# A change to a kernel

A Trainium2 kernel in raw Bass. Each change is traced through the code before it is run; then its result is given, and at the end why.

## The inputs

From the reference program:

~~~python
D_MODEL = 1024
BATCH = 1
SEQ = 512
DEPTH = 1
A_HEADS = 8
A_KV_HEADS = 2
A_HEAD_DIM = 64
WINDOW = 128
BLOCK = 128
N_BUCKETS = 32
MAX_DISTANCE = 128
B_HEADS = 4
B_KEY_DIM = 64
B_VAL_DIM = 128
B_RANK = 16
GATE_TAU = 16.0
CHUNK = 64
N_GROUPS = 4
EXPERTS_PER_GROUP = 8
TOP_K = 2
D_EXPERT = 256
EPS = 1e-6
NEG_INF = -1e30
IN_SPLITS = (
    A_HEADS * A_HEAD_DIM,
    A_KV_HEADS * A_HEAD_DIM,
    A_KV_HEADS * A_HEAD_DIM,
    B_HEADS * B_KEY_DIM,
    B_HEADS * B_KEY_DIM,
    B_HEADS * B_VAL_DIM,
    B_HEADS * B_VAL_DIM,
    B_RANK,
    D_MODEL,
    D_MODEL,
)
IN_WIDTH = sum(IN_SPLITS)
kernel_name = "hybrid_swa_gla_hier_moe_encoder"
_drawn_inputs = setup_inputs
def setup_inputs(seed: int = 0) -> dict:
    key = jax.random.key(seed)
    ks = jax.random.split(key, 22)
    f32 = jnp.float32
    def nrm(k, shape, scale):
        return jax.random.normal(k, shape, f32) * scale
    bk = B_HEADS * B_KEY_DIM
    return {
        "x": nrm(ks[0], (BATCH, SEQ, D_MODEL), 1.0),
        "w_in": nrm(ks[1], (DEPTH, D_MODEL, IN_WIDTH), D_MODEL ** -0.5),
        "rel_bias": nrm(ks[2], (N_BUCKETS, A_HEADS), 0.5),
        "attn_sink": nrm(ks[3], (DEPTH, A_HEADS), 0.5),
        "gla_wr_fwd": nrm(ks[4], (DEPTH, B_RANK, bk), B_RANK ** -0.5),
        "gla_br_fwd": nrm(ks[5], (DEPTH, bk), 0.1),
        "gla_wr_bwd": nrm(ks[6], (DEPTH, B_RANK, bk), B_RANK ** -0.5),
        "gla_br_bwd": nrm(ks[7], (DEPTH, bk), 0.1),
        "gla_norm": 1.0 + nrm(ks[8], (DEPTH, B_VAL_DIM), 0.01),
        "w_branch_a": nrm(ks[9], (DEPTH, A_HEADS * A_HEAD_DIM, D_MODEL), (A_HEADS * A_HEAD_DIM) ** -0.5),
        "w_branch_b": nrm(ks[10], (DEPTH, B_HEADS * B_VAL_DIM, D_MODEL), (B_HEADS * B_VAL_DIM) ** -0.5),
        "w_out": nrm(ks[11], (DEPTH, D_MODEL, D_MODEL), D_MODEL ** -0.5),
        "norm_mix": 1.0 + nrm(ks[12], (DEPTH, D_MODEL), 0.01),
        "norm_ffn": 1.0 + nrm(ks[13], (DEPTH, D_MODEL), 0.01),
        "router_group_w": nrm(ks[14], (DEPTH, D_MODEL, N_GROUPS), D_MODEL ** -0.5),
        "router_group_b": nrm(ks[15], (DEPTH, N_GROUPS), 0.01),
        "router_expert_w": nrm(ks[16], (DEPTH, D_MODEL, N_GROUPS * EXPERTS_PER_GROUP), D_MODEL ** -0.5),
        "router_expert_b": nrm(ks[17], (DEPTH, N_GROUPS * EXPERTS_PER_GROUP), 0.01),
        "expert_w_gate": nrm(ks[18], (DEPTH, N_GROUPS, EXPERTS_PER_GROUP, D_MODEL, D_EXPERT), D_MODEL ** -0.5),
        "expert_w_up": nrm(ks[19], (DEPTH, N_GROUPS, EXPERTS_PER_GROUP, D_MODEL, D_EXPERT), D_MODEL ** -0.5),
        "expert_w_down": nrm(ks[20], (DEPTH, N_GROUPS, EXPERTS_PER_GROUP, D_EXPERT, D_MODEL), D_EXPERT ** -0.5),
        "norm_final": 1.0 + nrm(ks[21], (D_MODEL,), 0.01),
    }
def setup_inputs(seed=0):
    import zlib
    import numpy as np
    out = dict(_drawn_inputs(seed))
    spreads = {}
    factors = {'attn_sink': 28.272,
     'gla_br_bwd': 2.861,
     'gla_norm': 17.917,
     'router_group_b': 44.267,
     'router_expert_b': 14.642,
     'norm_final': 30.056,
     'rel_bias': 2.855,
     'norm_ffn': 4.923}
    for name, (base, spread) in spreads.items():
        noise = np.random.default_rng([zlib.crc32(name.encode()), seed]).standard_normal(out[name].shape)
        drawn = base * np.exp(spread * noise) if base else spread * noise
        out[name] = __import__('jax').numpy.asarray(drawn.astype(out[name].dtype))
    for name, factor in factors.items():
        out[name] = (out[name] * factor).astype(out[name].dtype)
    return out
~~~

## The kernel

This version passes the check below. Parts that the changes do not touch are left out, as marked.

~~~python
import math
from contextlib import ExitStack
import numpy as np
import concourse.bass as bass
from concourse import mybir
F32 = mybir.dt.float32
F32R = mybir.dt.float32r
BF16 = mybir.dt.bfloat16
I32 = mybir.dt.int32
U32 = mybir.dt.uint32
ALU = mybir.AluOpType
ACT = mybir.ActivationFunctionType
AX = mybir.AxisListType.X
P = 128
SEQ = 512
D = 1024
NT = SEQ // P
KC = D // P
# ... lines 19 to 23 left out
GH, GK, GV, RANK = 4, 64, 128, 16
HALF = P // 2
TAU = 16.0
NG, NE = 4, 8
EXPERTS = NG * NE
FE = 256
# ... lines 30 to 35 left out
BG_AT = BV_AT + GH * GV
R_AT = BG_AT + GH * GV
NGRP = 4
GW = TOKW // NGRP
GATE_A, GATE_B = TOK0 + TOKW, TOK0 + TOKW + D
SLOTS = 64
PAIRS = EXPERTS // 2
LAST = PAIRS - 2
# ... lines 44 to 46 left out
CONST = {}
# ... lines 48 to 50 left out
    CONST[_name] = (_at, _at + _w)
    _at += _w
CONST_W = _at
IDENT = CONST["ident"][0]
# ... lines 55 to 89 left out
def hybrid_encoder(nc, x, w_in, rel_bias, attn_sink, wr_f, br_f, wr_b, br_b, gla_norm, w_a, w_b, w_out,
# ... lines 91 to 93 left out
    z_dram = nc.dram_tensor("expert_rows", (2 * SEQ, D), F32).ap()
    v_dram = nc.dram_tensor("bias_by_distance", (HEADS, 512), F32).ap()
    ctx = ExitStack()
    with ctx:
        def sb(name, shape, dt=F32):
            return ctx.enter_context(nc.sbuf_tensor(name, shape, dt))
        def sem(name):
            return ctx.enter_context(nc.semaphore(name))
        def place_at(at, name, width, dt=F32):
            with ExitStack() as gap:
# ... lines 104 to 112 stand in the diff
        gcol = sb("gcol", [P, KC])
        row_norms = sb("row_norms", [P, 6, NT])
        ss, rstd, ss2, rstd2, ss3, rstd3 = (row_norms[:, i_, :] for i_ in range(6))
        softmax = sb("softmax", [P, 4, 2])
        mx, nmx, den, esk = (softmax[:, i_, :] for i_ in range(4))
        dec = sb("dec", [P, GH, 2 * NT])
        between = sb("between", [P, GH, NT - 1])
        oss, ors = sb("oss", [P, NT, GH]), sb("ors", [P, NT, GH])
        half = sb("half", [P, GH])
        lg = sb("lg", [P, NT, NG + EXPERTS])
# ... lines 123 to 136 left out
        WSLOT = 2 * (3 * D * FE) // P
        PART = WSLOT // 6
        XH, XL = 0, KC * 512
        YA = XL + KC * 512
# ... lines 141 to 165 left out
        JOBW = KC * GW
# ... lines 167 to 191 left out
        MG = at_
        mg = v3(place_at(at_, "merged", KC * 512), 512)
        at_ += KC * 512
        YB = at_
# ... lines 196 to 225 left out
        turned_lg = place_at(YA + 2 * WSLOT + D, "turned_logits", SEQ)
        BOTH = HALF + NG + EXPERTS
        LT_BANK = {0: 0, 2: 2, 3: 4}
        both_halves = place_at(YA + 2 * WSLOT + D + SEQ, "both_halves", NG + EXPERTS)
        slot01 = place_at(YA, "slots01", 2 * WSLOT)
        slot2a, slot2b = place_at(MG, "slot2a", 2 * PART), place_at(RING2, "slot2b", 5 * PART)
        slot2c, slot2d = place_at(YA + 2 * WSLOT, "slot2c", PART), place_at(XL + 2 * D, "slot2d", PART)
        slot2e = place_at(2 * D, "slot2e", PART)
        assert YA + 2 * WSLOT + PART <= MG
        assert RING2 + 4 * PART >= END_ALL
# ... lines 236 to 245 stand in the diff
                      [(n_, 1), (n_, 2), (n_ + 1, 0)] if n_ + 1 < PAIRS else [(n_, 1), (n_, 2)])
# ... lines 247 to 260 stand in the diff
        h_silu, h_sb = place_at(SMALL, "h_silu", FE)[:, :], place_at(SMALL + FE, "h_sb", FE)[:, :]
        hT = v3(place_at(SMALL + 2 * FE, "hT", 2 * P), P)
        zt = place_at(YA + WSLOT, "zt", NT * 2 * D)[:, :].rearrange("p (t w n) -> p t w n", t=NT, w=2)
        gfin = place_at(YA + WSLOT + NT * 2 * D, "gfin", D)[:, :]
        junk3 = place_at(YA + WSLOT + NT * 2 * D + D, "squares3", D)
        ylast = [[place_at(MG + (2 * i_ + j_) * D, f"ylast{i_}{j_}", D, F32R)[:, :] for j_ in range(2)] for i_ in range(2)]
        spare = YA + WSLOT + NT * 2 * D + 2 * D
        owner = v3(place_at(spare, "owner", 2 * SEQ, F32R), SEQ)
        two_rows = place_at(spare + 2 * SEQ, "two_rows", P // 2)[:, :]
        assert spare + 2 * SEQ + P // 2 <= YA + 2 * WSLOT
# ... lines 271 to 275 left out
        TABLE, WEIGHTS = slice(256, 384), slice(384, 512)
# ... lines 277 to 299 left out
        m_in = [[s[f"{m}{k}"] for m in ("gate_in", "up_in", "down_in")] for k in range(4)]
# ... lines 301 to 311 left out
        def job_view(w, J):
            n = {"q": 256, "k": P, "tok": GW}[jobs[J][0]]
            at = (J % 2) * JOBW
# ... lines 315 to 337 left out
        def unit_used(eng, u):
            kind, side, j = units[u]
            if kind == "gate":
                eng.wait_ge(s["gate_done"], KC * side + j + 1)
            elif kind == "branch":
# ... lines 343 to 353 stand in the diff
        block = ctx.enter_context(nc.Block())
        def key_blocks(b):
            return list(range(max(0, b - 1), min(NT, b + 2)))
# ... lines 357 to 359 left out
        TOK_HALVES = {i: k for k, i in enumerate(i for i in range(NI - 1) if i not in QUIET)}
        assert len(TOK_HALVES) == 6 * NT
# ... lines 362 to 364 left out
        FB, TB, SCB = (5, 6), (4, 0), (7, 1)
# ... lines 366 to 376 left out
        def _(sp):
            def small_loads():
                wr_v = wr[0:RANK, :].rearrange("r (h d k) -> r d h k", h=GH, d=2)
                br_v = wr[RANK:RANK + 1, :].rearrange("r (h d k) -> r d h k", h=GH, d=2)
                small = [(wr_v[:, 0], wr_f.rearrange("r (h k) -> r h k", h=GH)),
                         (wr_v[:, 1], wr_b.rearrange("r (h k) -> r h k", h=GH)),
# ... lines 383 to 389 stand in the diff
                         (rb[:, NG:], re_b.partition_broadcast(P))]
                for dst, src in small:
                    sp.dma_start(dst, src).then_inc(s["small_in"], 16)
            for t in range(NT):
                sp.dma_start(x_in[:, t, :], x[t * P:(t + 1) * P, :]).then_inc(s[f"rows_in{t}"], 16)
                if t == 0:
                    sp.dma_start(K["ident"], c_mat[:, IDENT:IDENT + P]).then_inc(s["ident_in"], 16)
            for k in range(2 * len(jobs)):
# ... lines 398 to 400 left out
                if k == RAWS:
# ... lines 402 to 404 left out
                    sp.dma_start(cst[:, IDENT + P:], c_mat[:, IDENT + P:]).then_inc(s["const_in"], 16)
                    sp.dma_start(cst[:, 0:IDENT], c_mat[:, 0:IDENT]).then_inc(s["const_in"], 16)
# ... lines 407 to 413 left out
                else:
                    at = K0 if what[0] == "k" else TOK0 + GW * what[1]
                    n = P if what[0] == "k" else GW
                    sp.dma_start(dst, w_rows[:, cs, at:at + n]).then_inc(raw1_in[k % RAWS], 16)
            def load_unit(u):
# ... lines 419 to 422 left out
                if kind == "gate":
                    at = (GATE_A, GATE_B)[side] + P * j
                    sp.dma_start(dst.rearrange("p (c n) -> p c n", c=KC), w_rows[:, :, at:at + P]).then_inc(to, 16)
# ... lines 426 to 431 left out
                        sp.dma_start(d4[kv * DH:(kv + 1) * DH, :, :], rows.rearrange("(g d) n -> d g n", d=DH)).then_inc(to, 16)
                else:
                    sp.dma_start(dst.rearrange("p (c n) -> p c n", c=4),
# ... lines 435 to 441 stand in the diff
                    for e in range(2):
                        sp.dma_start(ring[EXTRA[2 * m + e]], (g_rows, u_rows, d_rows)[m][:, bass.ds(2 * pair + e, 1), :].rearrange(
                            "p e n -> p (e n)")).then_inc(m_in[1][m], 16)
# ... lines 445 to 451 stand in the diff
            for u in range(2):
                load_unit(u)
            for i in range(ZERO_PIECES):
# ... lines 455 to 458 left out
            load_part(6)
# ... lines 460 to 462 left out
            sp.wait_ge(s["br_done"], KC)
            sp.dma_start(gffn, norm_ffn.partition_broadcast(P)).then_inc(s["gain_in"], 16)
            for u in range(FREE, len(units)):
# ... lines 466 to 481 stand in the diff
            sp.wait_ge(s["lo_done"], HALVES + len(units))
            load_part(18)
            store_rows(0)
# ... lines 485 to 487 left out
            for t in range(2, NT):
                load_part(16 + t - 2)
                store_rows(t)
            sp.wait_ge(s["rl_done"], 4)
            load_part(21)
            sp.wait_ge(s["rl_done"], 6)
            load_part(19)
# ... lines 495 to 500 stand in the diff
                sp.wait_ge(s["g_done"], h + 1)
                for e in range(2):
                    load_half(R + e, h)
# ... lines 504 to 509 stand in the diff
            with sp.If(again > 0):
                used(2, LAST - 1)
                done = sp.alloc_register("sp_pairs_done")
                sp.reg_mov(done, 0)
                with sp.Fori(0, ROUNDS - 1) as r:
                    with sp.Fori(0, PAIRS) as j:
                        act_ = sp.value_load(acti[0:1, bass.ds(PAIRS * r + j, 1)], min_val=0, max_val=1)
                        with sp.If(act_ > 0):
                            n = LAST + sp.snap(done, min_val=0, max_val=P)
                            load_extra(j, lambda m: used(m, n - 1))
                            sp.reg_add(done, done, 1)
            sp.wait_ge(s["moe_done"], 1)
            for t in range(NT):
                rows = z_dram[2 * P * t:2 * P * (t + 1), :].rearrange("(p w) n -> p w n", w=2)
# ... lines 524 to 529 stand in the diff
            for t in range(NT):
                sp.wait_ge(s["f_last"], t + 1)
                sp.dma_start(out[t * P:(t + 1) * P, :], x2[:, t, :]).then_inc(s["out_done"], 16)
            sp.wait_ge(s["out_done"], 16 * NT)
        @block.gpsimd
        def _(pool):
# ... lines 536 to 539 left out
            def inverse_root(dst, sums, n):
                nc.gpsimd.tensor_scalar(dst, sums, 1.0 / n, EPS, ALU.mult, ALU.add).then_inc(s["mean_done"], 1)
# ... lines 542 to 544 left out
            for t in range(NT):
                pool.wait_ge(s["ssA_done"], t + 1)
                inverse_root(rstd[:, t:t + 1], ss[:, t:t + 1], D).then_inc(s["rstd_done"], 1)
# ... lines 548 to 561 left out
            for b in range(NT):
                pool.wait_ge(s["o_sq"], b + 1)
                inverse_root(ors[:, b, :], oss[:, b, :], GV).then_inc(s["rstd_done"], 1)
            for t in range(NT):
                pool.wait_ge(s["ssA_done"], NT + t + 1)
                inverse_root(rstd2[:, t:t + 1], ss2[:, t:t + 1], D).then_inc(s["rstd_done"], 1)
# ... lines 568 to 598 left out
            for n in range(LAST):
                if n + 2 < PAIRS - 1:
                    gather(n + 2, n + 2, n % 2, True)
                else:
                    pool.wait_ge(s["dn_done"], 2 * (LAST - 1))
                    nc.gpsimd.memset(xg_last, 0.0).then_inc(s["xg_zero"], 1)
# ... lines 605 to 607 left out
            for k in range(2):
                pool.wait_ge(s[f"scattered{k}"], 16 * (LAST // 2))
            again = pool.value_load(acti[0:1, (ROUNDS - 1) * PAIRS:(ROUNDS - 1) * PAIRS + 1], min_val=0, max_val=1)
            with pool.If(again > 0):
# ... lines 612 to 615 left out
                with pool.Fori(0, ROUNDS - 1) as r:
                    with pool.Fori(0, PAIRS) as j:
                        act_ = pool.value_load(acti[0:1, bass.ds(PAIRS * r + j, 1)], min_val=0, max_val=1)
                        with pool.If(act_ > 0):
# ... lines 620 to 625 left out
                            pool.wait_ge(s["scattered1"], 16 * dv + 16 * (LAST // 2 + 1))
# ... lines 627 to 636 left out
        def _(pe):
# ... lines 638 to 642 left out
            def product(out_, stat, mov, first, last):
                for q_, (a_, b_) in enumerate(THREE):
                    ins_ = mm(out_, stat[a_], mov[b_], start=first and q_ == 0, stop=last and q_ == 2)
# ... lines 646 to 730 left out
            def gate_or_branch(u, cs=range(KC)):
# ... lines 732 to 737 left out
                if kind == "gate":
# ... lines 739 to 741 left out
                    for c in cs:
                        ws = [w[:, u % 2, c * P:(c + 1) * P] for w in (wh2, wl2)]
                        ins_ = product(bank[FB[j % 2]][:, :], ws, (xh[:, c, :], xl[:, c, :]), c == 0, c == KC - 1)
                    if KC - 1 in cs:
                        ins_.then_inc(s["gate_done"], 1)
                else:
# ... lines 748 to 750 left out
                    for o in (o for o in range(2) if 4 * o in cs):
                        pe.wait_ge(s["sig_done"], KC * side + 2 * j + o + 1)
                        for c in range(4):
                            ws = [w[:, u % 2, c * 256 + o * P:c * 256 + (o + 1) * P] for w in (wh2, wl2)]
                            ins_ = product(bank[FB[o]][:, :], ws, [y_[:, c, :] for y_ in ys], c == 0, c == 3)
                        ins_.then_inc(s["br_done"], 1)
            def turn_r():
                pe.wait_ge(s["mx_done"], NI)
                pe.wait_ge(s["tok_out"], NGRP * NT)
                for b in range(NT):
                    ins_ = tr(bank[0][0:RANK, b * P:(b + 1) * P], tok[:, b, R_AT:R_AT + RANK])
                ins_.then_inc(s["rt_done"], 1)
# ... lines 763 to 781 left out
            def whole_decay(b):
                pe.wait_ge(s["la_done"], NT + 2)
                for h in range(GH):
                    at = (h * NT + b) * 2
                    ins_ = mm(bank[TB[1]][:, at:at + 2], la[:, b, h * P:(h + 1) * P], K["ind"], start=True, stop=True)
                ins_.then_inc(s["dk_done"], 1)
# ... lines 788 to 830 left out
            def outputs(b):
# ... lines 832 to 839 left out
                for h in range(GH):
                    cols = slice(h * GV, (h + 1) * GV)
                    mm(o[:, cols], S_all[:, b, h * P:(h + 1) * P], tok[:, b, BV_AT + h * GV:BV_AT + (h + 1) * GV],
                       start=True, stop=False, skip_group_check=True)
                    ins = mm(o[:, cols], qdT[:, h, b * P:(b + 1) * P], st[:, b, cols], start=False, stop=True,
                             skip_group_check=True)
# ... lines 846 to 909 left out
            def route(t0, t1):
# ... lines 911 to 913 left out
                for c in range(KC):
                    at = (c % 2) * HALF
# ... lines 916 to 947 left out
            for u in range(NT):
                ins = mm(bank[4][0:1, P:P + EXPERTS], onesb[:, 0:1], selb[:, u, :], start=(u == 0), stop=(u == NT - 1),
                         skip_group_check=True)
# ... lines 951 to 953 left out
            for k in range(2 * NT):
                pe.wait_ge(s["hot_done"], k + 1)
                ins = mm(bank[3][:, TABLE][:, 0:PAIRS], hot[:, k, :], by_pair[:, k, :], start=(k == 0), stop=(k == 2 * NT - 1),
                         skip_group_check=True)
            ins.then_inc(s["first_done"], 1)
            keep_busy(17)
            def slot_weights():
                pe.wait_ge(s["hTs_done"], 1)
                pe.wait_ge(s["hot_done"], 2 * NT + 1)
                for k in range(2 * NT):
                    ins_ = mm(bank[3][:, WEIGHTS][:, 0:PAIRS], hot[:, k, :].bitcast(F32), by_weight[:, k, :], start=(k == 0),
                              stop=(k == 2 * NT - 1), skip_group_check=True)
                ins_.then_inc(s["ws_done"], 1)
            def later_tables():
                pe.wait_ge(s["hot_done"], 6 * NT + 1)
                for k in range(2 * NT):
                    ins_ = mm(bank[3][:, TABLE], hot2[:, k, :], tokens_at[:, k, :], start=(k == 0), stop=(k == 2 * NT - 1),
                              skip_group_check=True)
                ins_.then_inc(s["first_done"], 1)
                pe.wait_ge(s["hot_done"], 8 * NT + 1)
                for k in range(2 * NT):
                    ins_ = mm(bank[3][:, WEIGHTS], hot2[:, k, :].bitcast(F32), weights_at[:, k, :], start=(k == 0),
                              stop=(k == 2 * NT - 1), skip_group_check=True)
                ins_.then_inc(s["ws_done"], 1)
            def turn_x(n, k, loads):
                pe.wait_ge(s[f"gathered{k}"], 16 * loads)
                xv = xg[k].rearrange("p (q c) -> p c q", c=KC)
                for c in range(KC):
                    ins = tr(bank[c // 4][:, (c % 4) * P:(c % 4 + 1) * P], xv[:, c, :])
# ... lines 983 to 989 stand in the diff
                        pe.wait_ge(s["xgt_outA"], n + 1)
                    if m == 0 and c == KC // 2:
# ... lines 992 to 998 stand in the diff
                pe.wait_ge(s["h_done"], n + 1)
                hv = h_sb.rearrange("p (q j) -> p j q", j=2)
                for j in range(2):
# ... lines 1002 to 1008 stand in the diff
                pe.wait_ge(s["y_outD"], n + 1)
                for f in range(2):
# ... lines 1011 to 1017 stand in the diff
            turn_x(0, 0, 1)
            gate_or_up(0, 0, *weights_of(0), halved=True)
            for n in range(LAST):
                gate_or_up(n, 1, *weights_of(n))
                if n + 1 < LAST:
                    turn_x(n + 1, (n + 1) % 2, (n + 1) // 2 + 1)
                turn_h(n)
                if n + 1 < LAST:
# ... lines 1026 to 1047 left out
            def last_turn(i):
                k = (LAST + i) % 2
                pe.wait_ge(s[f"gathered{k}"], 16 * ((LAST + i) // 2 + 1))
                xv = (xg_in, xg_last)[i].rearrange("p (q c) -> p c q", c=KC)
                for c in range(KC):
                    ins = tr(bank[c // 4][:, (c % 4) * P:(c % 4 + 1) * P], xv[:, c, :])
                    if c % 4 == 3:
# ... lines 1055 to 1067 stand in the diff
                pe.wait_ge(s["lh_done"], i + 1)
                hv = h_sb.rearrange("p (q j) -> p j q", j=2)
                for j in range(2):
                    ins = tr(bank[3][:, j * P:(j + 1) * P], hv[:, j, :])
# ... lines 1072 to 1085 stand in the diff
                for q_ in range(2):
                    ins = mm(bank[at][:, :], owner[:, i, tt * P:(tt + 1) * P],
                             ylast[i][q_][:, f * 512:(f + 1) * 512], start=(first and q_ == 0), stop=(q_ == 1), skip_group_check=True)
                return ins
            def rows_to_tokens(tt, f, at):
                for h in range(2):
                    ins = mm(bank[at][h * P // 2:(h + 1) * P // 2, :], two_rows, zt[:, tt, h, f * 512:(f + 1) * 512],
                             start=False, stop=True, skip_group_check=True)
# ... lines 1094 to 1133 left out
        def _(act):
            A = nc.scalar.activation
# ... lines 1136 to 1148 left out
            def split_high(k):
                J = k // 2
# ... lines 1151 to 1155 left out
                for raw, h, _ in half_pieces(k):
                    ins_ = A(h, raw, ACT.Copy)
                ins_.then_inc(s["hi_done"], 1)
# ... lines 1159 to 1225 left out
            def rT_evac():
                act.wait_ge(s["rt_done"], 1)
                act.wait_ge(s["s_zero"], 4)
                for at in (0, 64):
                    A(rT[at:at + RANK, :], bank[0][0:RANK, :], ACT.Copy).then_inc(s["lr_hi"], 1)
            def wr_high():
                act.wait_ge(s["s_zero"], 1)
                for at in (0, 32):
                    A(wr3[at:at + RANK + 1, :], wr, ACT.Copy).then_inc(s["lr_hi"], 1)
# ... lines 1235 to 1284 left out
            def silu_gate():
                act.wait_ge(s["tok_out"], NGRP * NT)
                g_all = tok[:, :, BG_AT:BG_AT + GH * GV]
                A(g_all, g_all, ACT.Silu).then_inc(s["silu_done"], 1)
            def squares(b):
                act.wait_ge(s["o_done"], b + 1)
                for h in range(GH):
                    ins_ = A(la[:, b, h * GV:(h + 1) * GV], bank[TB[b % 2]][:, h * GV:(h + 1) * GV], ACT.Square,
                             accum_out=oss[:, b, h:h + 1])
                ins_.then_inc(s["o_sq"], 1)
# ... lines 1295 to 1333 left out
            def row_squares(t):
                act.wait_ge(s["x2_done"], 2 * (t + 1))
# ... lines 1336 to 1360 left out
            def silu(n):
                act.wait_ge(s["u2_done"], n + 1)
                A(h_silu, bank[2][:, 0:FE], ACT.Silu).then_inc(s["silu2_done"], 1)
            def y_evac(n, k, waits, weight):
                act.wait_ge(s["dn_done"], 2 * n + 1)
                if waits is not None:
# ... lines 1367 to 1396 left out
            def last_x(i):
                act.wait_ge(s["lx_done"], 2 * i + 1)
                A(xgT[:, 0:4, :], bank[0][:, :].rearrange("p (c n) -> p c n", c=4), ACT.Copy).then_inc(s["lx_out"], 1)
            def last_silu(i):
                act.wait_ge(s["lu_last"], i + 1)
                A(h_silu, bank[2][:, 0:FE], ACT.Silu).then_inc(s["lsilu_done"], 1)
# ... lines 1403 to 1413 left out
            for t in range(NT):
# ... lines 1415 to 1421 left out
                A(rstd3[:, t:t + 1], ss3[:, t:t + 1], ACT.Copy, scale=1.0 / D, bias=EPS).then_inc(s["ssA_done"], 1)
        @block.vector
        def _(dve):
# ... lines 1425 to 1434 left out
            def scaled(t):
                dve.wait_ge(s["rstd_done"], t + 1)
                V.tensor_scalar(x_in[:, t, :], x_in[:, t, :], rstd[:, t:t + 1], None, ALU.mult).then_inc(s["xn_done"], 1)
            for t in range(NT):
                scaled(t)
            def split_low(k):
                dve.wait_ge(s["hi_done"], k + 1)
                for raw, h, l in half_pieces(k):
                    ins_ = V.tensor_tensor(l, raw, h.bitcast(F32), ALU.subtract)
                ins_.then_inc(s["lo_done"], 1)
            split_low(0)
            dve.wait_ge(s["gcol_done"], 1)
            for c in range(KC):
# ... lines 1448 to 1450 left out
                V.scalar_tensor_tensor(out=xl[:, c, :], in0=bank[c][:, :], scalar=gcol[:, c:c + 1],
                                       in1=xh[:, c, :].bitcast(F32), op0=ALU.mult, op1=ALU.subtract).then_inc(s["xl_done"], 1)
# ... lines 1453 to 1480 left out
            V.tensor_copy(beforeb[:], K["before"]).then_inc(s["cb_done"], 1)
# ... lines 1482 to 1484 left out
            def maxima(i):
                b, h = items[i]
                kb = key_blocks(b)
                n, at = P * len(kb), P * (kb[0] - b + 1)
# ... lines 1489 to 1499 left out
                V.tensor_scalar(nmx[:, i % 2:i % 2 + 1], mx[:, i % 2:i % 2 + 1], -1.0, None, ALU.mult).then_inc(s["nmx_done"], 1)
            def normalise(i):
# ... lines 1502 to 1506 left out
                V.tensor_scalar(p_sb[:, j, 0:n], p_sb[:, j, 0:n], den[:, j:j + 1], None, ALU.mult).then_inc(s["norm_done"], 1)
# ... lines 1508 to 1511 left out
            def split_low_piece(k, part):
# ... lines 1513 to 1515 left out
                for raw, h, l in half_pieces(k):
                    ins_ = V.tensor_tensor(l[:, cs], raw[:, cs], h[:, cs].bitcast(F32), ALU.subtract)
                if part == 1:
                    ins_.then_inc(s["lo_done"], 1)
# ... lines 1520 to 1578 left out
            def u_evac(b):
# ... lines 1580 to 1582 left out
                for rows, n in ((slice(0, GK), b + 1), (slice(GK, P), b - 1)):
                    if 0 <= n < NT:
                        ins_ = V.tensor_tensor(st[rows, n, :].rearrange("p (h n) -> p h n", h=GH),
                                               bank[2 + b % 2][rows, :].rearrange("p (h n) -> p h n", h=GH),
                                               bc(between[rows, :, min(b, n)], GV), ALU.mult)
                ins_.then_inc(s["u_out"], 1)
                dve.wait_ge(s["u_out"], b + 1)
            def state_forward(k):
                for h in range(GH):
                    cols = slice(h * GV, (h + 1) * GV)
                    ins_ = V.scalar_tensor_tensor(out=st[0:GK, k + 1, cols], in0=st[0:GK, k, cols],
# ... lines 1594 to 1596 left out
            def state_backward(n):
                for h in range(GH):
                    cols = slice(h * GV, (h + 1) * GV)
                    ins_ = V.scalar_tensor_tensor(out=st[GK:P, n - 1, cols], in0=st[GK:P, n, cols],
                                                  scalar=between[GK:P, h, n - 1:n], in1=st[GK:P, n - 1, cols],
                                                  op0=ALU.mult, op1=ALU.add)
                link(ins_)
                if n == 1:
                    dve.sem_inc(s["st_done"], 1)
            def gate_weights():
# ... lines 1607 to 1613 stand in the diff
            def normed_gla(b):
                dve.wait_ge(s["rstd_done"], NT + b + 1)
                if b >= 2:
                    dve.wait_ge(s["yt_done"], b - 1)
                for h in range(GH):
                    cols = slice(h * GV, (h + 1) * GV)
                    ins_ = V.scalar_tensor_tensor(out=e12[:, b % 2, cols], in0=bank[TB[b % 2]][:, cols],
                                                  scalar=ors[:, b, h:h + 1], in1=tok[:, b, BG_AT + h * GV:BG_AT + (h + 1) * GV],
                                                  op0=ALU.mult, op1=ALU.mult)
                ins_.then_inc(s["yt_in"], 1)
# ... lines 1624 to 1627 left out
            def merge(side, jj):
                for j in (2 * jj, 2 * jj + 1):
# ... lines 1630 to 1633 left out
                    V.tensor_tensor(gated, gated, bank[FB[j % 2]][:, :], ALU.mult).then_inc(s["mul_done"], 1)
# ... lines 1635 to 1675 left out
            def residual(t):
                if t == 0:
                    dve.wait_ge(s["res_in"], 16 * NT)
                for n in range(2):
                    k = 2 * t + n
                    dve.wait_ge(s["wo_done"], k + 1)
                    cols = slice(n * 512, (n + 1) * 512)
                    V.tensor_tensor(x2[:, t, cols] if t < NT - 1 else bank[k][:, :], x2[:, t, cols], bank[k][:, :], ALU.add
                                    ).then_inc(s["x2_done"], 1)
            def normed(t):
# ... lines 1686 to 1688 left out
                V.scalar_tensor_tensor(out=hn_st[:, t, :], in0=rows_of(t), scalar=rstd2[:, t:t + 1], in1=gffn,
                                       op0=ALU.mult, op1=ALU.mult).then_inc(s["hn_done"], 1)
# ... lines 1691 to 1744 left out
            V.tensor_tensor(shifted, g_lg, bc(gmax, NG), ALU.subtract).then_inc(s["rexp_in"], 1)
# ... lines 1746 to 1796 left out
            def later_tables():
                later = slice(PAIRS, P)
# ... lines 1799 to 1805 left out
                for k in range(2 * NT):
                    V.tensor_scalar(tokens_at[:, k, :], K["iota"], pf[:, 1, k:k + 1], K["tokval"][:, k:k + 1],
                                    ALU.is_equal, ALU.mult).then_inc(s["hot_done"], 1)
                dve.wait_ge(s["first_done"], 2)
                V.tensor_scalar(ztab[:, later], bank[3][:, TABLE][:, later], float(NOWHERE), None, ALU.add).then_inc(s["tabs_done"], 1)
                dve.wait_ge(s["tabs_done"], 2)
                V.tensor_scalar(gtab[:, later], ztab[:, later], 1, None, ALU.logical_shift_right).then_inc(s["tabs_done"], 1)
                for k in range(2 * NT):
                    V.tensor_scalar(weights_at[:, k, :], K["iota"], pf[:, 1, k:k + 1],
                                    wts[:, k // NT, k % NT:k % NT + 1], ALU.is_equal, ALU.mult).then_inc(s["hot_done"], 1)
                dve.wait_ge(s["ws_done"], 2)
                V.tensor_copy(wtab[:, later], bank[3][:, WEIGHTS][:, later]).then_inc(s["ws_out"], 1)
# ... lines 1818 to 1821 left out
            def hidden(n):
                dve.wait_ge(s["silu2_done"], n + 1)
                V.tensor_tensor(h_sb, h_silu, bank[2][:, FE:2 * FE], ALU.mult).then_inc(s["h_done"], 1)
# ... lines 1825 to 1827 left out
            def y_evac(n, k, waits, weight):
                dve.wait_ge(s["dn_done"], 2 * n + 2)
                if waits is not None:
                    dve.wait_ge(s[f"scattered{k}"], 16 * waits)
                V.tensor_scalar(y_sb[:, 512:1024], bank[5][:, :], weight, None, ALU.mult).then_inc(s["y_outD"], 1)
# ... lines 1833 to 1853 left out
            V.tensor_tensor(by_weight, by_weight, bc(wts[:].rearrange("p w t -> p (w t)"), PAIRS), ALU.mult).then_inc(s["hot_done"], 1)
# ... lines 1855 to 1884 left out
            def last_x(i):
                dve.wait_ge(s["lx_done"], 2 * i + 2)
# ... lines 1887 to 1891 left out
            def last_hidden(i):
                dve.wait_ge(s["lsilu_done"], i + 1)
                V.tensor_tensor(h_sb, h_silu, bank[2][:, FE:2 * FE], ALU.mult).then_inc(s["lh_done"], 1)
# ... lines 1895 to 1897 left out
            def last_low(i, f):
                dve.wait_ge(s["ly_hi"], 2 * i + f + 1)
                cols = slice(f * 512, (f + 1) * 512)
                V.scalar_tensor_tensor(out=ylast[i][1][:, cols], in0=bank[4 + f][:, :], scalar=wtab[:, LAST + i:LAST + i + 1],
                                       in1=ylast[i][0][:, cols].bitcast(F32), op0=ALU.mult, op1=ALU.subtract).then_inc(s["ly_lo"], 1)
            def accumulate(n, t, f, at):
                cols = slice(f * 512, (f + 1) * 512)
                dve.wait_ge(s["comb_done"], n)
                V.tensor_tensor(x2[:, t, cols], x2[:, t, cols], bank[at][:, :], ALU.add).then_inc(s["f_acc"], 1)
# ... lines 1907 to 1933 left out
            def final_norm(t):
                dve.wait_ge(s["rstd_done"], 3 * NT + t + 1)
                V.scalar_tensor_tensor(out=x2[:, t, :], in0=rows_of(t), scalar=rstd3[:, t:t + 1], in1=gfin,
                                       op0=ALU.mult, op1=ALU.mult).then_inc(s["f_last"], 1)
# ... lines 1938 to 1970 left out
~~~

## The check

Each version is built for the chip and then run in the instruction-level simulator with its race detector on. The run must end, and the outputs must be finite and agree with the reference within bounds. A version can fail by a data race, a semaphore race, a deadlock, NaN or inf, wrong values, a read of memory that it has not written, or a refusal by the build. The simulator fills memory that was never written with NaN and refuses most reads of bytes that still belong to an earlier tile.

## Change 1, to the kernel above

~~~diff
--- before.py
+++ after.py
@@ -104,9 +104,11 @@
                 if at:
                     gap.enter_context(nc.sbuf_tensor(f"below_{name}", [P, at], F32))
                 return gap.enter_context(nc.sbuf_tensor(name, [P, width], dt))
-        rw = sb("rw", [P, KC, NG + EXPERTS])
-        gn = sb("gn", [P, GV])
-        cst = sb("cst", [P, CONST_W])
+        GN_AT = KC * (NG + EXPERTS)
+        CST_AT = GN_AT + GV
+        fixed = sb("fixed", [P, CST_AT + CONST_W])
+        rw = fixed[:, 0:GN_AT].rearrange("p (c n) -> p c n", c=KC)
+        gn, cst = fixed[:, GN_AT:CST_AT], fixed[:, CST_AT:]
         K = {n: cst[:, a:b] for n, (a, b) in CONST.items()}
         rb = sb("rb", [P, NG + EXPERTS])
         sink = sb("sink", [P, HEADS])
@@ -236,10 +238,12 @@
         nil_rows = place_at(RING2 + 4 * PART, "nil_rows", D)[:, :]
         part0, part1 = ([slot01[:, (k_ + i_) * PART:(k_ + i_ + 1) * PART] for i_ in range(6)] for k_ in (0, 6))
         behind = [slot2b[:, i_ * PART:(i_ + 1) * PART] for i_ in range(5)]
-        ring = (part0 + [behind[4], behind[3]] + part1 + [slot2a[:, i_ * PART:(i_ + 1) * PART] for i_ in range(2)]
-                + behind[0:3] + [slot2c[:, :], slot2d[:, :], slot2e[:, :]])
+        split = (fixed[:, 0:PART // 2], place_at(YB + 3 * D, "slot2f", PART // 2)[:, :])
+        assert PART // 2 <= CST_AT + CONST["before"][1] and PART // 2 <= CST_AT + IDENT and PART // 2 == D
+        ring = (part0 + [behind[4]] + part1 + [slot2a[:, i_ * PART:(i_ + 1) * PART] for i_ in range(2)]
+                + [behind[3]] + behind[0:3] + [slot2c[:, :], slot2d[:, :], slot2e[:, :], split])
         R = len(ring)
-        EXTRA = (8, 9, 10, 11, 16, 17)
+        EXTRA = (7, 8, 9, 4, 5, 6)
         turns = [(0, 0)]
         for n_ in range(PAIRS):
             turns += ([(n_, 1), (n_ + 1, 0), (n_, 2)] if n_ + 1 < LAST else
@@ -247,14 +251,15 @@
         order = [(n_, m_, e_) for n_, m_ in turns for e_ in range(2)]
         place_of = {w_: i_ % R for i_, w_ in enumerate(order)}
         at_the_end = {place_of[w_] for w_ in order[6 * LAST:]}
-        assert len(place_of) == 6 * PAIRS and not at_the_end & (set(EXTRA) | set(range(8, 16)))
+        assert len(place_of) == 6 * PAIRS and not at_the_end & (set(EXTRA) | set(range(7, 15)))
         assert all(n_ >= LAST for n_, _, _ in order[6 * LAST:])
         HALVED = range(R, R + 2)
         ZERO_PIECES = 2 * NT
-        arrived = {(n_, m_): sum(32 if q_ in HALVED else 16 for q_, (p_, w_, _) in enumerate(order)
+        arrived = {(n_, m_): sum(32 if q_ in HALVED or ring[q_ % R] is split else 16 for q_, (p_, w_, _) in enumerate(order)
                                  if w_ == m_ and p_ % 4 == n_ % 4 and p_ <= n_) for n_ in range(PAIRS) for m_ in range(3)}
+        assert all(arrived[LAST - 1, m_] == 128 for m_ in range(3)) and (LAST - 1) % 4 == 1
         xg_in, xg_extra, xg_last = (place_at(a_, n_, D)[:, :] for a_, n_ in
-                                    ((XL + D, "xg"), (MG, "xg_extra"), (YA + WSLOT + NT * 2 * D + D, "xg_last")))
+                                    ((XL + D, "xg"), (MG, "xg_extra"), (YA + WSLOT + (NT - 1) * 2 * D, "xg_last")))
         xg = [xg_in, xg_in, xg_extra]
         xgT = v3(place_at(0, "xgT", D), P)
         y_sb = place_at(D, "y", D)[:, :]
@@ -343,11 +348,13 @@
                 eng.wait_ge(s["br_done"], KC * side + 2 * j + 2)
             else:
                 eng.wait_ge(s["out_used"], j + 1)
-        def slot_views(n):
-            own = [ring[EXTRA[i] if n is None else place_of[n, i // 2, i % 2]] for i in range(6)]
-            gu = [[own[2 * m + e].rearrange("p (c n) -> p c n", c=KC) for e in range(2)] for m in range(2)]
-            dn = [own[4 + e].rearrange("p (j n) -> p j n", j=2) for e in range(2)]
-            return gu, dn
+        def weights(n, m, e, a, b):
+            at = ring[EXTRA[2 * m + e] if n is None else place_of[n, m, e]]
+            if at is not split:
+                return at[:, a:b]
+            return at[a // D][:, a % D:a % D + b - a]
+        def down_rows(n, e, j, f):
+            return weights(n, 2, e, j * D + f * 512, j * D + (f + 1) * 512)
         g_rows = e_gate.rearrange("e (p c) n -> p e (c n)", p=P)
         u_rows = e_up.rearrange("e (p c) n -> p e (c n)", p=P)
         d_rows = e_down.rearrange("e (p j) n -> p e (j n)", p=P)
@@ -383,7 +390,7 @@
                          (br_v[:, 0], br_f.rearrange("(a h k) -> a h k", a=1, h=GH)),
                          (br_v[:, 1], br_b.rearrange("(a h k) -> a h k", a=1, h=GH)),
                          (sink[:], attn_sink.partition_broadcast(P)),
-                         (gn[:], gla_norm.partition_broadcast(P)),
+                         (gn, gla_norm.partition_broadcast(P)),
                          (rw[:, :, 0:NG], rg_w.rearrange("(c p) n -> p c n", p=P)),
                          (rw[:, :, NG:], re_w.rearrange("(c p) n -> p c n", p=P)),
                          (rb[:, 0:NG], rg_b.partition_broadcast(P)),
@@ -435,7 +442,11 @@
                                  w_b.rearrange("(k p) n -> p k n", p=P)[:, :, 256 * j:256 * (j + 1)]).then_inc(to, 16)
             def load_part(q):
                 pair, m, e = order[q]
-                sp.dma_start(ring[q % R], (g_rows, u_rows, d_rows)[m][:, 2 * pair + e, :]).then_inc(m_in[pair % 4][m], 16)
+                if ring[q % R] is split:
+                    load_half(q, 0)
+                    load_half(q, 1)
+                else:
+                    sp.dma_start(ring[q % R], (g_rows, u_rows, d_rows)[m][:, 2 * pair + e, :]).then_inc(m_in[pair % 4][m], 16)
             def load_extra(pair, waits):
                 for m in range(3):
                     waits(m)
@@ -445,7 +456,7 @@
             def load_half(q, h):
                 pair, m, e = order[q]
                 cols = slice(h * PART // 2, (h + 1) * PART // 2)
-                sp.dma_start(ring[q % R][:, cols], (g_rows, u_rows, d_rows)[m][:, 2 * pair + e, cols]).then_inc(m_in[pair % 4][m], 16)
+                sp.dma_start(split[h] if ring[q % R] is split else ring[q % R][:, cols], (g_rows, u_rows, d_rows)[m][:, 2 * pair + e, cols]).then_inc(m_in[pair % 4][m], 16)
             sp.wait_ge(s["lo_done"], 2 * len(jobs))
             sp.wait_ge(s["xg_zero"], 1)
             FREE = 18
@@ -466,16 +477,16 @@
                 load_unit(u)
                 k = u - FREE
                 if k < 12:
-                    load_part(k if k < 6 else 2 + k)
+                    load_part(k if k < 6 else 1 + k)
                 if k == 8:
                     sp.wait_ge(s["br_done"], 2 * KC)
                 if k >= 12:
                     sp.wait_ge(s["ml_done"], KC)
-                    load_part(2 + k)
+                    load_part(1 + k)
                 if 8 <= k < 8 + NT:
                     sp.dma_start(x2[:, k - 8, :], x[(k - 8) * P:(k - 7) * P, :]).then_inc(s["res_in"], 16)
             sp.wait_ge(s["merged"], KC)
-            load_part(7)
+            load_part(15)
             def store_rows(t):
                 sp.wait_ge(s["hn_done"], t + 1)
                 sp.dma_start(hn_dram[t * P:(t + 1) * P, :], hn_st[:, t, :]).then_inc(s["hn_out"], 16)
@@ -495,6 +506,8 @@
             sp.wait_ge(s["hn_out"], 16 * (ZERO_PIECES + NT))
             sp.wait_ge(s["hT_done"], 2 * NT)
             load_part(20)
+            sp.wait_ge(s["x2_done"], 2 * NT)
+            load_part(22)
             def used(m, n):
                 sp.wait_ge(s[("g_done", "u2_done", "dn_done")[m]], (n + 2, n + 1, 2 * (n + 1))[m])
             for h in range(2):
@@ -504,6 +517,9 @@
             for q in range(R + 2, 6 * PAIRS):
                 n, m, _ = order[q - R]
                 used(m, n)
+                later, m, e = order[q]
+                if later >= LAST - 1 and (m, e) == (2, 0):
+                    used(2, later - 4)
                 load_part(q)
             sp.wait_ge(s["act_done"], 1)
             again = sp.value_load(acti[0:1, (ROUNDS - 1) * PAIRS:(ROUNDS - 1) * PAIRS + 1], min_val=0, max_val=1)
@@ -524,6 +540,8 @@
                 if t < 2:
                     sp.dma_start(zt[:, t], rows).then_inc(s[f"rows_in{t}"], 16)
                 else:
+                    if t == NT - 1:
+                        sp.wait_ge(s["lx_done"], 4)
                     rows = z_dram[2 * P * t:2 * P * (t + 1), :].rearrange("(i p) n -> p i n", i=2)
                     sp.dma_start(zt[:, t], rows).then_inc(s[f"rows_in{t}"], 16)
             sp.dma_start(gfin, norm_final.partition_broadcast(P)).then_inc(s["gain_in"], 16)
@@ -983,7 +1001,6 @@
                     if c % 4 == 3:
                         ins.then_inc(s["xt_done"], 1)
             def gate_or_up(n, m, own, k, loads, halved=False):
-                gu, _ = slot_views(own)
                 pe.wait_ge(m_in[k][m], loads(m))
                 for c in range(KC):
                     if m == 0 and c == 0:
@@ -992,7 +1009,7 @@
                         pe.wait_ge(s["xgt_outD"], n + 1)
                     for e in range(2):
                         ins = mm(bank[2][e * SLOTS:(e + 1) * SLOTS, m * FE:(m + 1) * FE], xgT[:, c, e * SLOTS:(e + 1) * SLOTS],
-                                 gu[m][e][:, c], start=(c == 0), stop=(c == KC - 1), skip_group_check=True)
+                                 weights(own, m, e, c * FE, (c + 1) * FE), start=(c == 0), stop=(c == KC - 1), skip_group_check=True)
                     if c == KC - 1 or (halved and c == KC // 2 - 1):
                         ins.then_inc(s[("g_done", "u2_done")[m]], 1)
             def turn_h(n):
@@ -1002,7 +1019,6 @@
                     ins = tr(bank[3][:, j * P:(j + 1) * P], hv[:, j, :])
                 ins.then_inc(s["ht_done"], 1)
             def down(n, own, k, loads):
-                _, dn = slot_views(own)
                 pe.wait_ge(s["hTs_done"], n + 1)
                 pe.wait_ge(m_in[k][2], loads(2))
                 pe.wait_ge(s["y_outA"], n + 1)
@@ -1011,7 +1027,7 @@
                     for j in range(2):
                         for e in range(2):
                             ins = mm(bank[4 + f][e * SLOTS:(e + 1) * SLOTS, :], hT[:, j, e * SLOTS:(e + 1) * SLOTS],
-                                     dn[e][:, j, f * 512:(f + 1) * 512], start=(j == 0), stop=(j == 1), skip_group_check=True)
+                                     down_rows(own, e, j, f), start=(j == 0), stop=(j == 1), skip_group_check=True)
                     ins.then_inc(s["dn_done"], 1)
             def weights_of(n):
                 return n, n % 4, lambda m: arrived[n, m]
@@ -1055,13 +1071,12 @@
                         ins.then_inc(s["lx_done"], 1)
             def last_gate_up(i, m):
                 own, k, loads = weights_of(LAST + i)
-                gu, _ = slot_views(own)
                 pe.wait_ge(s["lx_out"], 2 * (i + 1))
                 pe.wait_ge(m_in[k][m], loads(m))
                 for c in range(KC):
                     for e in range(2):
                         ins = mm(bank[2][e * SLOTS:(e + 1) * SLOTS, m * FE:(m + 1) * FE], xgT[:, c, e * SLOTS:(e + 1) * SLOTS],
-                                 gu[m][e][:, c], start=(c == 0), stop=(c == KC - 1), skip_group_check=True)
+                                 weights(own, m, e, c * FE, (c + 1) * FE), start=(c == 0), stop=(c == KC - 1), skip_group_check=True)
                 if m == 1:
                     ins.then_inc(s["lu_last"], 1)
             def last_turn_h(i):
@@ -1072,14 +1087,13 @@
                 ins.then_inc(s["lht_done"], 1)
             def last_down(i):
                 own, k, loads = weights_of(LAST + i)
-                _, dn = slot_views(own)
                 pe.wait_ge(s["lhT_done"], i + 1)
                 pe.wait_ge(m_in[k][2], loads(2))
                 for f in range(2):
                     for j in range(2):
                         for e in range(2):
                             ins = mm(bank[4 + f][e * SLOTS:(e + 1) * SLOTS, :], hT[:, j, e * SLOTS:(e + 1) * SLOTS],
-                                     dn[e][:, j, f * 512:(f + 1) * 512], start=(j == 0), stop=(j == 1), skip_group_check=True)
+                                     down_rows(own, e, j, f), start=(j == 0), stop=(j == 1), skip_group_check=True)
                     ins.then_inc(s["ldn_done"], 1)
             def to_tokens(i, f, tt, at, first):
                 pe.wait_ge(s["ly_lo"], 2 * i + f + 1)
@@ -1607,7 +1621,7 @@
                 dve.wait_ge(s["silu_done"], 1)
                 for b in range(NT):
                     g_all = tok[:, b, BG_AT:BG_AT + GH * GV].rearrange("p (h n) -> p h n", h=GH)
-                    ins_ = V.tensor_tensor(g_all, g_all, gn[:].unsqueeze(1).to_broadcast([P, GH, GV]), ALU.mult)
+                    ins_ = V.tensor_tensor(g_all, g_all, gn.unsqueeze(1).to_broadcast([P, GH, GV]), ALU.mult)
                 link(ins_)
                 V.tensor_tensor(both_halves[:, :], K["ident"][:, 0:NG + EXPERTS], K["ident"][:, HALF:BOTH], ALU.add
                                 ).then_inc(s["cb_done"], 1)
~~~

### Trace

1. Hunks in order.
 - `rw`, `gn`, `cst` become views of one tensor `fixed`.
 - `ring` gains `split` (`fixed[:, 0:1024]` plus `slot2f` at `YB + 3 * D`). `behind[3]` moves from place 7 to 15, and `EXTRA` changes.
 - The `at_the_end` range and `arrived` change, and `xg_last` moves.
 - `slot_views` becomes `weights`/`down_rows`, and the `gn` operand changes form.
 - `load_part`/`load_half` handle `split`.
 - The early load indices shift. `load_part(15)` replaces `load_part(7)`, and `load_part(22)` is added after `x2_done`.
 - `used(2, later - 4)` is added near the end, and an `lx_done` wait before `zt[3]`.
 - The PE weight operands and the DVE `gn` operand are rewritten.

2. Sizes. `WSLOT` = 2·3·1024·256/128 = 12288, so `PART` = 2048 and `PART // 2` = 1024 = D. The ring is 6+1+6+2+1+3+3+1 = 23 places, so R = 23 (22 before). `CST_AT` = 288 + 128 = 416. `fixed` holds the same number of columns as the three old tensors, so space grows by nothing of note.

3. Are the new weight operands the right columns? Gate/up asks for `c * FE` to `(c + 1) * FE`. For `split`, c = 3 gives half 0, columns 768:1024, and c = 4 gives half 1, columns 0:256. No range crosses 1024. `down_rows` with j = 1, f = 1 asks for 1536:2048, half 1 columns 512:1024. The shapes match the old views. `weights(None, ...)` uses places 4 to 9, never 22.

4. Early loads. With FREE = 18, k = 0..5 loads 0..5 and k = 6..11 loads 7..12, which are the part1 slots that old indices 8..13 held. From k = 12 come 13 and 14, the `slot2a` slots formerly 14 and 15. `load_part(15)` lands in `behind[3]`, at the point where old 7 did. Loads 16 to 21 keep their slots. Each old slot is filled under its old wait, so the memory side closes.

5. The order list. Turns are 0:(0,0), 1:(0,1), 2:(1,0), 3:(0,2), and generally (n,1), (n+1,0), (n,2) at 3n+1, 3n+2, 3n+3 for n below 13. Part q belongs to turn q // 2. So q = 22 is turn 11, which is (4,0) with e = 0; q = 23 is (4,0,1); q = 24 is (3,2,0).

6. The halved loads 23 and 24 reuse places 0 and 1, the gate weights of pair 0. `sp.wait_ge(s["g_done"], h + 1)` frees each half. The counts include them: `arrived[4,0]` = 32 + 32 + 32 = 96, and `arrived[3,2]` = 32 + 16 = 48. The `split` parts are q = 22, 45, 68, 91, meaning (4,0,0), (7,1,1), (11,1,0), (15,0,1). None is a pair with n % 4 = 1, so the assert of 128 holds.

7. Semaphore reuse in the middle. Pairs n and n+4 share `m_in[n % 4][m]`. A part (n+4, m, 0) sits 24 places after (n, m, 0). With R = 23 it waits for order index i+1, which is (n, m, 1), so PE has passed its wait on the same semaphore. For (n+4, m, 1) the awaited part is later still.

8. Semaphore reuse at the end. (13,2,0) is q = 82, and 82 - 23 = 59 is (10,0,1), one turn before (9,2) at turn 30. That would leave down(9)'s wait unordered with the new increment. The added `used(2, later - 4)` waits for `dn_done` 20 and closes it. (14,2,0) at q = 88 and (15,2,0) at q = 94 have the same gap, closed the same way. The m = 0 and m = 1 parts there, such as q = 84 against (9,2,0) after (10,0), are already behind the right turns.

9. Semaphore reuse at the start. q = 22 is (4,0,0), so its two `load_half` DMAs add 16 each to `m_in[0][0]`. That is the semaphore of parts 0 and 1, on which `gate_or_up(0, 0, ...)` waits for `arrived[0,0]` = 32. What orders the new increments after that wait? The lines before the load are `sp.wait_ge(s["hT_done"], 2 * NT)` and `sp.wait_ge(s["x2_done"], 2 * NT)`. Both are met by work before the end of routing, while PE reaches `gate_or_up(0, 0)` only after routing, the tables, a gather and `turn_x(0, 0, 1)`. The first `g_done` wait on SP comes after `load_part(22)`. In the old ring q = 22 was halved and stood behind `g_done >= 1`, hence behind PE's wait.

10. Could the completion of parts 0 and 1 be ordered before part 22 by other means? No printed SP line waits on `m_in`, and no printed line that feeds `x2_done` or `hT_done` does. All four transfers are issued from SP, but the Trainium skill on DMA says completion is not FIFO per issuing engine, and that two DMAs in flight sharing a semaphore can fill each other's count. So, with nothing that orders part 22 after part 1, 32 can be reached by part 0 (16) plus half of part 22 (16) while part 1 is still landing. PE would then read place 1 too early. In simulated time parts 0 and 1 are long done, so values would stay right; the ordering itself is missing.

11. Memory of part 22. The first half overwrites `rw`, `gn` and 608 constant columns. The assert keeps it short of `ident`, and `beforeb` is copied by DVE ahead of the residual adds. `gn` is read in `gate_weights` earlier on DVE. The readers of `rw` are in left-out lines, as are the tenants of `YB + 3 * D`.

12. `xg_last` now starts 6144 columns into part1, which is place 10. Its last tenant is q = 79 = (12,2,1). The memset waits `dn_done >= 26`, the end of down(12), which covers it. `zt[3]` shares these bytes, and `lx_done >= 4` means that both last transposes are finished.

13. Extra rounds. Places 4 to 9 last hold (11,2,1), (12,1), (13,0) and (12,2,0). `used(2, LAST - 1)` is waited first, so all are consumed. `at_the_end` is {15..22, 0..3}, disjoint from both sets in the assert. Place 13/14 last holds (13,2), and the extra gather follows the scatters of pair 13.

14. Weighing. Addresses, counts and end-of-ring waits hold. The one uncovered access is part 22's increment of `m_in[0][0]`, unordered with PE's wait for 32 and with parts 0 and 1. It is a static ordering fault, present on every schedule, and the forecast is a semaphore race. The doubt is whether a left-out line orders it, or whether the detector counts one queue's increments as ordered.

Verdict before the run: it fails with a semaphore race (chance of passing: 36 in 100).

### Result

The version passed the check. It also gave the right result on a Trainium2 chip.

## Why change 1 passed

A near version failed with a semaphore race:

~~~text
SemaphoreRace: SP (I-355) increments semaphore 218:down_in1 from 96 to 112 and is not ordered after PE (I-3605)'s wait for it >= 96, which can be met by SP (I-310) (incremented it to 80), SP (I-312) (incremented it to 96) and also by SP (I-312) (incremented it to 96) and this update: on hardware the wait may pass after either.
~~~

From that version to this one:

~~~diff
--- before.py
+++ after.py
@@ -244,5 +244,5 @@
                 + [behind[3]] + behind[0:3] + [slot2c[:, :], slot2d[:, :], slot2e[:, :], split])
         R = len(ring)
-        EXTRA = (7, 8, 9, 10, 4, 5)
+        EXTRA = (7, 8, 9, 4, 5, 6)
         turns = [(0, 0)]
         for n_ in range(PAIRS):
@@ -260,5 +260,5 @@
         assert all(arrived[LAST - 1, m_] == 128 for m_ in range(3)) and (LAST - 1) % 4 == 1
         xg_in, xg_extra, xg_last = (place_at(a_, n_, D)[:, :] for a_, n_ in
-                                    ((XL + D, "xg"), (MG, "xg_extra"), (YA + WSLOT + NT * 2 * D + D, "xg_last")))
+                                    ((XL + D, "xg"), (MG, "xg_extra"), (YA + WSLOT + (NT - 1) * 2 * D, "xg_last")))
         xg = [xg_in, xg_in, xg_extra]
         xgT = v3(place_at(0, "xgT", D), P)
@@ -518,4 +518,7 @@
                 n, m, _ = order[q - R]
                 used(m, n)
+                later, m, e = order[q]
+                if later >= LAST - 1 and (m, e) == (2, 0):
+                    used(2, later - 4)
                 load_part(q)
             sp.wait_ge(s["act_done"], 1)
@@ -538,4 +541,6 @@
                     sp.dma_start(zt[:, t], rows).then_inc(s[f"rows_in{t}"], 16)
                 else:
+                    if t == NT - 1:
+                        sp.wait_ge(s["lx_done"], 4)
                     rows = z_dram[2 * P * t:2 * P * (t + 1), :].rearrange("(i p) n -> p i n", i=2)
                     sp.dma_start(zt[:, t], rows).then_inc(s[f"rows_in{t}"], 16)
~~~

The weakest place is the seam where the turns change from `[(n_, 1), (n_ + 1, 0), (n_, 2)]` to the end order. `(13, 2)` sits 11 turns after `(9, 2)`, not 12. Part 82 is `(13, 2, 0)`, and 82 - 23 = 59 is `(10, 0, 1)`, in turn 29. Down of pair 9 is turn 30, so `used(m, n)` alone lets part 82 go before PE's wait.

The message matches. `arrived[9, 2]` is 96, likely I-310 and I-312 are pair 9's two down parts, and I-355 is part 82, raising `down_in1` to 112. The rule comes from the message: an increment that could help meet a wait, and that the wait did not count, must be ordered after that wait or after the increments that the wait counted. The DMA page gives the hardware reason: completion is not FIFO per issuing engine.

`used(2, later - 4)` waits for `dn_done` 20, after down of pair 9. Parts 88 and 94 have the same gap, closed by 22 and 24. With R = 22, 82 - 22 = 60 was `(9, 2, 0)` itself, which protected the earlier kernel.

The move of `xg_last` also matters. The near address lies in place 11, whose last part, 80, is `(13, 1, 0)`. The memset after `dn_done` 26 could meet it (not run as a separate fault). Place 10 last holds `(12, 2, 1)`.

The trace in hindsight. The conclusion of step 10, "the ordering itself is missing", and its use in step 14 went wrong. The facts of step 9 hold: part 22 is `(4, 0, 0)` and adds 32 to `m_in[0][0]`, where PE first waits for 32. What failed is the conclusion "a static ordering fault, present on every schedule". It took the absence of a printed wait on `m_in` for proof that no order exists. The printed SP code puts `rl_done` 4 and 6, `hn_out`, `hT_done` and `x2_done` ahead of `load_part(22)`. Step 9 weighed only the last two and step 10 never traced the producers of `rl_done`.

The checker reported no race there. Which edge orders it, the simulator and chip passes do not name. Step 14 called a possible fault present on every schedule, although it also named the doubt that a left-out line orders it.

Steps 7, 12 and 13 recount correctly. Step 8 does too, except for one slip: part 84 waits for 84 - 23 = 61, which is `(9, 2, 1)` and not `(9, 2, 0)`. Both ask for `dn_done` 20, so its conclusion stands. The second risk, at the seam, is absent from the passing version because of `used(2, later - 4)`.

To carry over. When a ring of weight slots changes length, recompute for every reused load semaphore which consumer `order[q - R]` waits for, especially where the turn pattern changes. Call an increment unordered only after following every wait ahead of it to its producer.
